# A change to a kernel

A Trainium2 kernel in raw Bass. Each change is traced through the code before it is run; then its result is given, and at the end why.

## The inputs

From the reference program:

~~~python
D_MODEL = 1024
BATCH = 1
SEQ = 512
DEPTH = 1
CHUNK = 64
Q_BLOCK = 128
D_CONV = D_MODEL // 2
CONV_WIDTH = 31
N_DIFF_HEADS = 4
DIFF_HEAD_DIM = 64
VALUE_HEAD_DIM = 2 * DIFF_HEAD_DIM
D_ATTN = N_DIFF_HEADS * VALUE_HEAD_DIM
D_IN = 2 * D_CONV + 3 * D_ATTN
REL_BUCKETS = 32
REL_MAX_DIST = 128
N_EXPERTS = 32
TOP_K = 4
D_FF = D_MODEL
SWIGLU_LIMIT = 7.0
SWIGLU_ALPHA = 1.702
MOE_BLOCK = 128
EPS = 1e-5
kernel_name = "hybrid_conv_diffattn_moe_block"
_drawn_inputs = setup_inputs
def setup_inputs(seed: int = 0) -> dict:
    key = jax.random.key(seed)
    ks = jax.random.split(key, 21)
    f32 = jnp.float32
    def nrm(k, shape, scale):
        return jax.random.normal(k, shape, f32) * scale
    return {
        "x": nrm(ks[0], (BATCH, SEQ, D_MODEL), 1.0),
        "norm_mix_g": 1.0 + nrm(ks[1], (DEPTH, D_MODEL), 0.02),
        "w_in": nrm(ks[2], (DEPTH, D_MODEL, D_IN), D_MODEL ** -0.5),
        "conv_w": nrm(ks[3], (DEPTH, CONV_WIDTH, D_CONV), CONV_WIDTH ** -0.5),
        "conv_b": nrm(ks[4], (DEPTH, D_CONV), 0.01),
        "conv_ln_g": 1.0 + nrm(ks[5], (DEPTH, D_CONV), 0.02),
        "conv_ln_b": nrm(ks[6], (DEPTH, D_CONV), 0.01),
        "q_norm_g": 1.0 + nrm(ks[7], (DEPTH, 2, DIFF_HEAD_DIM), 0.02),
        "k_norm_g": 1.0 + nrm(ks[8], (DEPTH, 2, DIFF_HEAD_DIM), 0.02),
        "lambda_qk": nrm(ks[9], (DEPTH, 4, DIFF_HEAD_DIM), 0.1),
        "subln_g": 1.0 + nrm(ks[10], (DEPTH, VALUE_HEAD_DIM), 0.02),
        "rel_bias": nrm(ks[11], (REL_BUCKETS, N_DIFF_HEADS), 0.5),
        "w_out": nrm(ks[12], (DEPTH, D_CONV + D_ATTN, D_MODEL), (D_CONV + D_ATTN) ** -0.5),
        "norm_ffn_g": 1.0 + nrm(ks[13], (DEPTH, D_MODEL), 0.02),
        "router_w": nrm(ks[14], (DEPTH, D_MODEL, N_EXPERTS), D_MODEL ** -0.5),
        "router_b": nrm(ks[15], (DEPTH, N_EXPERTS), 0.01),
        "w_gate_up": nrm(ks[16], (DEPTH, N_EXPERTS, D_MODEL, 2 * D_FF), D_MODEL ** -0.5),
        "b_gate_up": nrm(ks[17], (DEPTH, N_EXPERTS, 2 * D_FF), 0.01),
        "w_down": nrm(ks[18], (DEPTH, N_EXPERTS, D_FF, D_MODEL), D_FF ** -0.5),
        "b_down": nrm(ks[19], (DEPTH, N_EXPERTS, D_MODEL), 0.01),
    }
def setup_inputs(seed=0):
    import zlib
    import numpy as np
    out = dict(_drawn_inputs(seed))
    spreads = {}
    factors = {'conv_b': 3.393, 'conv_ln_b': 3.882, 'router_b': 3.047, 'b_gate_up': 8.0, 'b_down': 8.0}
    for name, (base, spread) in spreads.items():
        noise = np.random.default_rng([zlib.crc32(name.encode()), seed]).standard_normal(out[name].shape)
        drawn = base * np.exp(spread * noise) if base else spread * noise
        out[name] = __import__('jax').numpy.asarray(drawn.astype(out[name].dtype))
    for name, factor in factors.items():
        out[name] = (out[name] * factor).astype(out[name].dtype)
    return out
~~~

## The kernel

This version passes the check below. Parts that the changes do not touch are left out, as marked.

~~~python
import math
from contextlib import ExitStack
import concourse.bass as bass
from concourse import mybir
F32 = mybir.dt.float32
F32R = mybir.dt.float32r
I32 = mybir.dt.int32
U32 = mybir.dt.uint32
ALU = mybir.AluOpType
ACT = mybir.ActivationFunctionType
AX = mybir.AxisListType
P = 128
S, D = 512, 1024
T, KT = S // P, D // P
DC = 512
# ... lines 16 to 18 left out
E, TOPK, FF = 32, 4, 1024
# ... lines 20 to 30 left out
CW = 2048
RING, FRONT_RING, HI = 12, 6, 3
# ... lines 33 to 35 left out
UP, DOWN = 8, 4
# ... lines 37 to 53 left out
def build(nc, x, norm_mix_g, w_in, conv_w, conv_b, conv_ln_g, conv_ln_b, q_norm_g, k_norm_g,
# ... lines 55 to 57 left out
    with ctx:
        base = (nc.sbuf_base + 63) // 64 * 64
        def at(name, shape, dt, offset):
            return nc.alloc_sbuf_tensor_at(name, shape, dt, offset=base + offset)
        def sem(name):
            return ctx.enter_context(nc.semaphore(name))
# ... lines 64 to 66 left out
        c0 = (RING + HI) * CW * 4
        diag = at("diag", [P, PE_TAPS, P], F32, 4 * CW * 4)
        ident = at("ident", [P, P], F32, c0)
        tri = at("tri", [P, P], F32, c0 + 1024)
        inv_dc = at("inv_dc", [P, P], F32, c0 + 1536)
        ones = at("ones", [P, P], F32, c0 + 2048)
        tri_r = at("tri_r", [P, P], F32R, c0 + 512)
        ones_r = at("ones_r", [P, P], F32R, c0 + 1536)
# ... lines 75 to 86 left out
        eps, spare = vecs[:, 23:24], vecs[:, 29:30]
# ... lines 88 to 99 left out
        r0 = c0 + 7168
# ... lines 101 to 114 left out
        h1 = at("h1", [P, T, D], F32, r0)
# ... lines 116 to 131 left out
        qk_ss = at("qk_ss", [P, 2, 32], F32, c0 + 3072)
        qk_rstd = at("qk_rstd", [P, 2, 32], F32, c0 + 3328)
        att = at("att", [P, 2, 8], F32, c0 + 3584)
        inv_sum = at("inv_sum", [P, T * H], F32, c0 + 3648)
        hn = at("hn", [P, T, D], F32, r0 + 49152)
        hnT = at("hnT", [P, 2, KT * P], F32, r0 + 66048)
# ... lines 138 to 147 stand in the diff
        dest = at("dest", [P, T, TOPK], I32, k0 + 3456)
        payload = at("payload", [P, T, TOPK, 2], I32, k0 + 3520)
        idx8 = at("idx8", [P, 8], U32, k0 + 3776)
        top8 = at("top8", [P, T, 8], F32, k0 + 3808)
        f96 = at("f96", [P, 24], F32, k0 + 3936)
        slot0_i = at("slot0_i", [P, 4], I32, k0 + 4096)
# ... lines 154 to 156 left out
        pos = at("pos", [P, T, E], F32, r0 + 29696)
# ... lines 158 to 160 left out
        xg = at("xg", [P, D], F32, r0 + 16384)
# ... lines 162 to 164 left out
        aT_lo = at("aT_lo", [P, KT, P], F32R, r0 + 32768)
# ... lines 166 to 177 stand in the diff
        bias_rows = nc.dram_tensor("bias_rows", [H, P * REL], F32).ap()
        hn_rows = nc.dram_tensor("hn_rows", [S, D], F32).ap()
# ... lines 180 to 182 left out
        tab_loaded, gmix_loaded, small_loaded = sem("tab_loaded"), sem("gmix_loaded"), sem("small_loaded")
# ... lines 184 to 202 stand in the diff
        scores_done, max_ready, exp_done, pd_ready = (
# ... lines 204 to 211 left out
        out_done, h1_done, payload_made = sem("out_done"), sem("h1_done"), sem("payload_made")
        ss2_done, hn_ready, hnT_done, hnT_evac, logits_done = (
            sem("ss2_done"), sem("hn_ready"), sem("hnT_done"), sem("hnT_evac"), sem("logits_done"))
        top_ready, gate_exp, mask_ready, rank_done, pay_ready, rows_scattered = (
            sem("top_ready"), sem("gate_exp"), sem("mask_ready"), sem("rank_done"), sem("pay_ready"),
            sem("rows_scattered"))
        e96_ready, count_done, flag_ready, prefix_done, tables_ready, items_done, items_ready = (
            sem("e96_ready"), sem("count_done"), sem("flag_ready"), sem("prefix_done"), sem("tables_ready"),
            sem("items_done"), sem("items_ready"))
        bhl_hi, bhl_ready, bhl_moved, b_dn_loaded = sem("bhl_hi"), sem("bhl_ready"), sem("bhl_moved"), sem("b_dn_loaded")
# ... lines 222 to 228 left out
        lin_ready, sig_ready, act_ready = (
# ... lines 230 to 239 stand in the diff
        mask_copied = sem("mask_copied")
        out_stored = sem("out_stored")
# ... lines 242 to 253 left out
        MEAN, CENTRE, SQUARE, VARIANCE, DEVIATION, NORM, SILU, SPLIT, FIRST_TILE = 5, 5, 5, 6, 6, 7, 7, 8, 9
        TAPS_BESIDE = 5
# ... lines 256 to 261 stand in the diff
        FRONT_USES = [FRONT_SLOT.count(s) for s in range(RING)]
# ... lines 263 to 270 left out
        FIRST_HI = HI
# ... lines 272 to 274 left out
        def _(sp):
            for t in range(T):
                sp.dma_start(h1[:, t, :], x[t * P:(t + 1) * P, :]).then_inc(x_loaded[t], 16)
            for c in range(N_FRONT):
# ... lines 279 to 286 left out
                if c < 4:
                    first = (c % 2) * DC + (c // 2) * 256
# ... lines 289 to 295 left out
                sp.dma_start(ring[:, FRONT_SLOT[c], :].rearrange("p (k n) -> p k n", k=parts),
                             src.rearrange("(k p) n -> p k n", p=P)).then_inc(slot_loaded[FRONT_SLOT[c]], 16)
            def load_up(number, expert, k):
                sp.dma_start(ring[:, slot(number), :], w_gate_up[expert, k * P:(k + 1) * P, :]
                             ).then_inc(slot_loaded[slot(number)], 16)
            def load_down(number, expert, j):
# ... lines 302 to 307 stand in the diff
                    sp.wait_ge(hn_stored, 16 * T)
                if m == PER_ITEM - 2:
                    sp.wait_ge(bhl_ready, 2)
                if m == PER_ITEM - 1:
                    sp.wait_ge(bhl_moved, 16)
                if m >= PER_ITEM:
                    sp.wait_ge(chunk_used, chunk(0, m) - PER_ITEM + 1)
                elif m >= FRONT_RING:
                    last = max(c for c in range(N_FRONT) if FRONT_SLOT[c] == slot(m))
                    sp.wait_ge(chunk_used, last + 1)
# ... lines 318 to 321 left out
            sp.wait_ge(items_ready, 1)
# ... lines 323 to 344 left out
        def _(pool):
# ... lines 346 to 410 left out
            def gather(n, index):
# ... lines 412 to 417 left out
                pool.indirect_dma_start(
                    out=xg[:, :], out_offset=None, in_=hn_rows,
# ... lines 420 to 426 stand in the diff
                        in_=payload[:, t, j, :], in_offset=None, bounds_check=E * S - 1,
                        oob_is_err=False).then_inc(rows_scattered, 16)
            pool.wait_ge(logits_done, T)
            pool.wait_ge(bhl_ready, 2)
            pool.dma_start(b_hl[:, :], b_split[:, :]).then_inc(bhl_moved, 16)
# ... lines 432 to 438 left out
            pool.wait_ge(rows_scattered, 16 * T * TOPK)
# ... lines 440 to 448 left out
            def move_slots(b):
                steps = 4 * (b - 1)
                token, gate = slice(0, 1), slice(1, 2)
                COPY = nc.gpsimd.tensor_copy
                COPY(slots_moved[:, :, token], slots[:, 1:5, token]).then_inc(move_step, 1)
                COPY(slots_moved[:, :, gate].bitcast(F32), slots[:, 1:5, gate].bitcast(F32)).then_inc(move_step, 1)
                pool.wait_ge(move_step, steps + 2)
                pool.sem_inc(pool_passed, 1)
                COPY(slots[:, 0:4, token], slots_moved[:, :, token]).then_inc(move_step, 1)
                COPY(slots[:, 0:4, gate].bitcast(F32), slots_moved[:, :, gate].bitcast(F32)).then_inc(move_step, 1)
# ... lines 459 to 466 left out
            pool.wait_ge(first_slots[0], 16)
# ... lines 468 to 473 stand in the diff
            with pool.Fori(1, last) as b:
# ... lines 475 to 488 left out
        def _(act):
# ... lines 490 to 502 left out
            def hi_front(c):
                act.wait_ge(slot_loaded[FRONT_SLOT[c]], 16 * FRONT_SLOT[:c + 1].count(FRONT_SLOT[c]))
                if c >= HI:
                    act.wait_ge(chunk_used, c - HI + 1)
                nc.scalar.activation(whi[:, c % HI, :], ring[:, FRONT_SLOT[c], :], ACT.Copy).then_inc(hi_ready, 1)
# ... lines 508 to 578 left out
            qk_turned(1, 1)
# ... lines 580 to 585 stand in the diff
                act.wait_ge(max_ready, 2 * (i + 1))
# ... lines 587 to 590 left out
            def o_out(i):
# ... lines 592 to 594 left out
                act.wait_ge(inv_ready, i + 1)
                o = bank(VALUE_BANK + i % 2)[:, 0:DV]
                nc.scalar.activation(o_tok[:, qb, cols], o, ACT.Copy, scale=inv_sum[:, i:i + 1]).then_inc(o_evac, 1)
                nc.scalar.activation(o, o, ACT.Square, scale=inv_sum[:, i:i + 1],
                                     accum_out=so[:, i:i + 1]).then_inc(o_evac, 1)
            def square_centred():
                act.wait_ge(centred, 1)
                nc.scalar.activation(ln_tmp[:, :, :], acc[:, :, :], ACT.Square).then_inc(squared, 1)
            def deviation():
                act.wait_ge(var_done, 1)
                nc.scalar.activation(std[:, :], bank(SPARE_BANK), ACT.Sqrt, bias=eps).then_inc(std_done, 1)
            def silu():
# ... lines 607 to 609 left out
                                         scale=ln_g[:, c:c + 1]).then_inc(silu_done, 1)
# ... lines 611 to 617 stand in the diff
                if i == 0:
# ... lines 619 to 624 left out
                nc.scalar.activation(pdT[:, i % 2, 0:(qb + 1) * P], bank(TURN_BANK)[:, 0:(qb + 1) * P],
                                     ACT.Copy).then_inc(pdT_evac, 1)
# ... lines 627 to 630 left out
            if len(units) <= HI13:
                hi_front(13)
            o_out(len(units) - 1)
            act.wait_ge(o_evac, 2 * len(units))
            nc.scalar.activation(rstdo[:, :], so[:, :], ACT.Sqrt, bias=eps, scale=1.0 / DV).then_inc(o_std, 1)
# ... lines 636 to 649 stand in the diff
                act.wait_ge(act_step, T + t + 1)
                nc.scalar.activation(rstd2[:, t:t + 1], ss2[:, t:t + 1], ACT.Sqrt, bias=eps, scale=1.0 / D).then_inc(ss2_done, 1)
            def turned(t):
                act.wait_ge(hnT_done, t + 1)
                if t >= 2:
                    act.wait_ge(lgT_done, t - 1)
                nc.scalar.activation(hnT[:, t % 2, :], bank(0, 2), ACT.Copy).then_inc(hnT_evac, 1)
            def logits_out(t):
# ... lines 658 to 660 left out
                nc.scalar.activation(lgT[:, :], bank(LOGITS[t])[0:E, 0:P], ACT.Copy).then_inc(lgT_evac, 1)
# ... lines 662 to 664 left out
            def gates_exp(t):
                act.wait_ge(top_ready, t + 1)
                nc.scalar.activation(gates[:, t, 0:4], top8[:, t, 0:4], ACT.Exp, bias=gates[:, t, 4:5],
                                     accum_out=gates[:, t, 5:6]).then_inc(gate_exp, 1)
            def hi_item(body, number):
                act.wait_ge(slot_loaded[slot(number)], loads(body, number))
# ... lines 671 to 687 stand in the diff
            logits_out(2)
# ... lines 689 to 695 stand in the diff
            gates_exp(2)
            hi_item(0, 2)
            gates_exp(3)
            def xgT_out(n):
                for half in range(2):
                    act.wait_ge(xgT_done, 2 * n + half + 1)
                    nc.scalar.activation(xT_hi[:, half * 4:half * 4 + 4, :], bank(6 + half), ACT.Copy).then_inc(xgT_hi, 1)
# ... lines 703 to 715 left out
            def y_out(n, used, place=0):
# ... lines 717 to 719 left out
                nc.scalar.activation(y_sb[:, :], bank(4, 2), ACT.Copy,
                                     scale=slots[:, place, 1:2].bitcast(F32)).then_inc(y_ready, 1)
            def body(b, first=False):
# ... lines 723 to 729 left out
                for j in range(2):
                    hi_item(b, 2 * UP + j)
                sigmoid(b + 1)
                hi_item(b, 2 * UP + 2)
                xgT_out(b + 2)
                hi_item(b, 2 * UP + 3)
# ... lines 736 to 753 stand in the diff
# ... lines 754 to 765 left out
        def _(dve):
            steps = 0
            def link(ins):
                nonlocal steps
                steps += 1
                ins.then_inc(dve_step, 1)
                dve.wait_ge(dve_step, steps)
            TT = nc.vector.tensor_tensor
            TS = nc.vector.tensor_scalar
            STT = nc.vector.scalar_tensor_tensor
            COPY = nc.vector.tensor_copy
# ... lines 777 to 785 left out
            def lo_front(c):
                dve.wait_ge(hi_ready, c + 1)
                TT(wlo[:, FRONT_SLOT[c], :], ring[:, FRONT_SLOT[c], :], whi[:, c % HI, :].bitcast(F32),
                   ALU.subtract).then_inc(lo_ready, 1)
# ... lines 790 to 913 left out
            def centre():
                dve.wait_ge(mean_done, 1)
                TT(acc[:, :, :], acc[:, :, :], bank(SPARE_BANK).unsqueeze(1).to_broadcast([P, 4, S]), ALU.subtract).then_inc(centred, 1)
            def norm():
# ... lines 918 to 921 left out
            def conv_lo():
                dve.wait_ge(conv_hi, 1)
                TT(uT_lo[:, 0:4, :], ln_tmp[:, :, :], uT_hi[:, 0:4, :].bitcast(F32), ALU.subtract).then_inc(mix_conv, 1)
            def add_tile(j):
# ... lines 926 to 931 left out
                TT(h1[:, t, cols], bank(CONV_BANK[j]), h1[:, t, cols], ALU.add).then_inc(h1_conv, 1)
            def conv_end():
                conv(DVE_TAPS)
                add_pe_taps()
            def lam():
                dve.wait_ge(lam_exp, 1)
                link(TT(rlam[:, 1:2], lam2[:, 1:2], lam2[:, 0:1], ALU.subtract))
# ... lines 939 to 945 stand in the diff
                if i + 1 < len(units):
                    row_max(i + 1)
                if i > FIRST_TILE:
                    add_tile(i - FIRST_TILE - 1)
# ... lines 950 to 963 left out
            for t in range(T):
                cols = slice(t * P, (t + 1) * P)
                dve.wait_ge(oT_hi, t + 1)
                STT(out=uT_lo[:, 4:8, cols], in0=bank(t).rearrange("p (h c) -> p h c", h=H), scalar=sg,
                    in1=uT_hi[:, 4:8, cols].bitcast(F32), op0=ALU.mult, op1=ALU.subtract).then_inc(mix_attn, 1)
            lo_front(13)
            add_tile(2 * T - 1)
            def add_rest(t):
                if t < T - 1:
                    dve.wait_ge(out_done, t + 1)
                else:
                    dve.wait_ge(chunk_used, N_FRONT)
                if t == 0:
                    dve.wait_ge(h1_conv, 2 * T)
                TT(h1[:, t, :], bank(4 + 2 * (t % 2), 2), h1[:, t, :], ALU.add).then_inc(h1_done, 1)
            def normalise(t):
# ... lines 980 to 982 left out
# ... lines 983 to 992 stand in the diff
                link(nc.vector.max(out=top8[:, t, :], in_=lg[:, t, :]))
                TS(gates[:, t, 4:5], top8[:, t, 0:1], -1.0, None, ALU.mult).then_inc(top_ready, 1)
                link(nc.vector.max_index(out=idx8[:, :], in_max=top8[:, t, :], in_values=lg[:, t, :]))
                link(COPY(gates[:, t, 8:12], idx8[:, 0:4]))
                link(TT(ones_of, iota_e[:, :].unsqueeze(1).to_broadcast([P, TOPK, E]),
                        gates[:, t, 8:12].unsqueeze(2).to_broadcast([P, TOPK, E]), ALU.is_equal))
                link(nc.vector.tensor_reduce(out=mask[:, t, 0, :], in_=ones_of.rearrange("p j e -> p e j"),
                                             axis=AX.X, op=ALU.add))
                COPY(mask_r[:, t, :], mask[:, t, 0, :]).then_inc(mask_ready, 1)
                COPY(mask[:, t, 1:3, :], mask[:, t, 0:1, :].to_broadcast([P, 2, E])).then_inc(mask_copied, 1)
            def position(t):
                dve.wait_ge(rank_done, t + 1)
                if t == 0:
                    dve.wait_ge(e96_ready, 2)
                link(TT(pos[:, t, :], bank(RANKS[t])[:, 0:E], row_e[:, :], ALU.add))
                TS(sel_rows[:, t, :], place_no[:, 0, :], pos[:, t, 0:1], mask[:, t, 0, 0:1], ALU.is_equal,
                   ALU.mult).then_inc(rows_chosen, 1)
            def next_lists():
                for t in range(T):
# ... lines 1012 to 1035 stand in the diff
                   ALU.subtract).then_inc(lo_ready, 1)
            def split_xgT(n):
                for half in range(2):
# ... lines 1039 to 1069 stand in the diff
            lo_item(0, 1)
# ... lines 1071 to 1073 left out
            TS(slot0_i[:, 1:AHEAD], bank(4)[:, 497:496 + AHEAD], float(NOWHERE), None, ALU.add).then_inc(slot0_ready, 1)
# ... lines 1075 to 1079 left out
            def places():
                dve.wait_ge(prefix_done, 1)
                link(COPY(f96[0:96, 1:2], bank(4)[0:96, 128:129]))
                TS(f96[0:96, 4:20], iota_e[0:96, 0:16], f96[0:96, 1:2], f96[0:96, 0:1], ALU.is_equal,
                   ALU.mult).then_inc(tables_ready, 1)
                COPY(item_e[:, 0:E], iota_e[:, :]).then_inc(tables_ready, 1)
            def items():
                dve.wait_ge(items_done, 1)
                COPY(item_e[:, E:ITEMS], bank(5)[:, 128:144]).then_inc(tables_ready, 1)
                COPY(item_row_i[0:1, 0:E], row_e[0:1, :]).then_inc(tables_ready, 1)
                COPY(item_row_i[0:1, E:ITEMS], bank(5)[0:1, 160:176]).then_inc(tables_ready, 1)
                nc.vector.memset(item_row_i[0:1, ITEMS:PLACES], 0).then_inc(tables_ready, 1)
                for i in range(2):
                    TS(last_item_i[0:1, i:i + 1], bank(5)[0:1, 208:209], float(E - 1 - i), None, ALU.add).then_inc(tables_ready, 1)
                dve.wait_ge(flag_ready, 1)
                dve.wait_ge(tables_ready, 8)
                COPY(item_e_i[0:1, :], item_e[0:1, :]).then_inc(items_ready, 1)
# ... lines 1097 to 1118 left out
            def act_out(n):
# ... lines 1120 to 1123 left out
                STT(out=act_sb[:, :], in0=sig[:, :], scalar=SILU_LIMIT, in1=lin[:, :], op0=ALU.min,
                    op1=ALU.mult).then_inc(act_ready, 1)
            def body(b, first=False):
                if not first:
                    lo_item(b, UP + 0)
                if not first:
# ... lines 1130 to 1132 left out
                lo_item(b, UP + 3)
# ... lines 1134 to 1139 stand in the diff
                clip(b + 1)
                lo_item(b, 2 * UP + 2)
                split_xgT(b + 2)
                lo_item(b, 2 * UP + 3)
# ... lines 1144 to 1166 stand in the diff
            last = dve.value_load(last_item_i[0:1, 0:1], min_val=E - 1, max_val=ITEMS - 1)
# ... lines 1168 to 1176 left out
        def _(pe):
            MM = nc.tensor.matmul
# ... lines 1179 to 1198 left out
            for c in range(4):
# ... lines 1200 to 1205 left out
                for o in range(2):
                    if c == 1 and o == 1:
                        pe.wait_ge(brow_evac, 1)
                    for k in range(KT):
# ... lines 1210 to 1212 left out
                        ins = split_mm(bank(2 * c + o), W_hi[:, wc], W_lo[:, wc], uT_hi[:, k, :], uT_lo[:, k, :],
                                       first=(k == 0), last=(k == KT - 1))
# ... lines 1215 to 1224 left out
            for c in range(4, 10):
# ... lines 1226 to 1235 left out
                for o in range(4):
                    for kk in range(4):
                        k, cols = 4 * kh + kk, slice(o * P, (o + 1) * P)
                        wk = slice(kk * 512, (kk + 1) * 512)
                        ins = split_mm(bank(first_bank + o), uT_hi[:, k, cols], uT_lo[:, k, cols], W_hi[:, wk], W_lo[:, wk],
                                       first=(c % 2 == 0 and kk == 0), last=(c % 2 == 1 and kk == 3))
# ... lines 1242 to 1284 left out
            def half_rows(o, c, t, done):
                n, kh = W_OUT[c - 10]
                W_hi, W_lo = whi[:, c % HI, :], wlo[:, FRONT_SLOT[c], :]
                for kk in range(4):
                    k, cols, wk = 4 * kh + kk, slice(t * P, (t + 1) * P), slice(kk * 512, (kk + 1) * 512)
                    ins = split_mm(o, uT_hi[:, k, cols], uT_lo[:, k, cols], W_hi[:, wk], W_lo[:, wk],
                                   first=(kk == 0), last=(kk == 3))
# ... lines 1292 to 1304 left out
            beside = {MEAN: means, VARIANCE: variance}
# ... lines 1306 to 1347 left out
            def out_rows(t):
                pe.wait_ge(mix_attn, t + 1)
                if t == 1:
                    pe.wait_ge(h1_conv, 2 * T)
                if t >= 2:
                    pe.wait_ge(h1_done, t - 1)
                o = 4 + 2 * (t % 2)
                half_rows(bank(o), 12, t, chunk_used if t == T - 1 else None)
                if t == 0:
                    pe.wait_ge(lo_ready, N_FRONT)
                half_rows(bank(o + 1), 13, t, chunk_used if t == T - 1 else out_done)
# ... lines 1359 to 1373 left out
            def turn_lg(t):
                pe.wait_ge(lgT_evac, t + 1)
                nc.tensor.transpose(bank(LOGITS[t])[:, P:P + E], lgT[:, :], ident[0:E, 0:E]).then_inc(logits_done, 1)
            def ranks(t):
                if t == 0:
                    pe.wait_ge(mix_attn, T)
                if t == 1:
                    pe.wait_ge(rows_chosen, 1)
                for s in range(t):
                    pe.wait_ge(mask_ready, s + 1)
                    MM(bank(RANKS[t])[:, 0:E], ones_r[:, :], mask_r[:, s, :], start=(s == 0), stop=False)
                pe.wait_ge(mask_ready, t + 1)
                MM(bank(RANKS[t])[:, 0:E], tri_r[:, :], mask_r[:, t, :], start=(t == 0), stop=True).then_inc(rank_done, 1)
# ... lines 1387 to 1393 left out
            def first_rows(t):
                pe.wait_ge(rows_chosen, t + 1)
                pe.wait_ge(hn_ready, t + 1)
                if t == 0:
                    pe.wait_ge(h1_done, T)
                for half in range(2):
                    for k in range(4):
                        d = (half * 4 + k) * P
                        ins = MM(bank(6 + half)[:, k * P:(k + 1) * P], hn[:, t, d:d + P], sel_rows[:, t, :],
                                 start=(t == 0 and k == 0), stop=(t == T - 1 and k == 3))
                    if t == T - 1:
                        ins.then_inc(xgT_done, 1)
            out_rows(0)
            out_rows(1)
            turn_h1(0)
# ... lines 1409 to 1431 stand in the diff
                pe.wait_ge(slot0_ready, 1)
                for t in range(T):
                    ins = MM(bank(4)[0:96, 128:129], mask[:, t, :, :].rearrange("p r e -> p (r e)"), ones[:, 0:1],
                             start=(t == 0), stop=(t == T - 1))
                ins.then_inc(count_done, 1)
            def prefix():
                pe.wait_ge(flag_ready, 1)
                MM(bank(4)[0:96, 128:129], tri[0:96, 0:96], f96[0:96, 0:1], start=True, stop=True).then_inc(prefix_done, 1)
            def item_table():
                pe.wait_ge(tables_ready, 2)
                pe.wait_ge(e96_ready, 8)
                MM(bank(5)[:, 128:145], e96[:, :], f96[0:96, 4:21], start=True, stop=True)
# ... lines 1444 to 1452 stand in the diff
                if isinstance(n, int) and n < 2:
# ... lines 1454 to 1470 left out
            def use_up(body, number, k):
                pe.wait_ge(lo_ready, chunk(body, number) + 1)
                W_hi, W_lo = whi[:, hi_of(number), :], wlo[:, slot(number), :]
                for o in range(4):
                    cols = slice(o * 512, (o + 1) * 512)
                    ins = split_mm(bank(o), xT_hi[:, k, :], xT_lo[:, k, :], W_hi[:, cols], W_lo[:, cols],
                                   first=(k == 0), last=False)
                ins.then_inc(chunk_used, 1)
            def bias_up(n):
                pe.wait_ge(sel_up_ready, n + 1)
                for o in range(4):
                    rows = slice(2 * E * (o % 2), 2 * E * (o % 2 + 1))
# ... lines 1483 to 1493 stand in the diff
                W_hi, W_lo = whi[:, hi_of(number), :], wlo[:, slot(number), :]
                for kk in range(2):
                    k = 2 * j + kk
                    for o in range(2):
                        cols = slice(kk * D + o * 512, kk * D + (o + 1) * 512)
                        ins = split_mm(bank(4 + o), aT_hi[:, k, :], aT_lo[:, k, :], W_hi[:, cols], W_lo[:, cols],
                                       first=(k == 0), last=(k == KT - 1))
                ins.then_inc(chunk_used, 1)
            def body(b, first=False):
                for k in range(UP):
                    if k == 0:
                        pe.wait_ge(lin_ready, b + 1)
# ... lines 1506 to 1514 stand in the diff
                    use_down(b, 2 * UP + j, j)
            pe.wait_ge(xgT_ready, 2)
            for k in range(UP):
# ... lines 1518 to 1521 left out
                if k == 2:
# ... lines 1523 to 1540 stand in the diff
            last = pe.value_load(last_item_i[0:1, 0:1], min_val=E - 1, max_val=ITEMS - 1)
# ... lines 1542 to 1569 left out
~~~

## The check

Each version is built for the chip and then run in the instruction-level simulator with its race detector on. The run must end, and the outputs must be finite and agree with the reference within bounds. A version can fail by a data race, a semaphore race, a deadlock, NaN or inf, wrong values, a read of memory that it has not written, or a refusal by the build. The simulator fills memory that was never written with NaN and refuses most reads of bytes that still belong to an earlier tile.

## Change 1, to the kernel above

~~~diff
--- before.py
+++ after.py
@@ -138,10 +138,9 @@
         g_ffn = at("g_ffn", [P, D], F32, r0 + 74240)
         k0 = r0 + 78336
         lg = at("lg", [P, T, E], F32, k0)
-        onehj = at("onehj", [P, 2, TOPK, E], F32, c0 + 3072)
+        onehj = at("onehj", [P, T, TOPK, E], F32, r0 + 36864)
         lgT = at("lgT", [E, P], F32, r0 + 65536)
-        onehj_late = at("onehj_late", [P, 2, TOPK, E], F32, r0 + 74240)
-        prod = at("prod", [P, TOPK, E], F32, k0 + 1024)
+        prod = at("prod", [P, T, TOPK, E], F32, r0 + 38912)
         mask = at("mask", [P, T, 3, E], F32, k0 + 1536)
         mask_r = at("mask_r", [P, T, E], F32R, c0 + 5504)
         gates = at("gates", [P, T, 16], F32, k0 + 3200)
@@ -166,12 +165,13 @@
         lin = at("lin", [P, FF], F32, r0 + 40960)
         sig = at("sig", [P, FF], F32, r0 + 45056)
         b_raw = at("b_raw", [P, 2 * FF], F32, 4 * CW * 4)
-        b_dn = at("b_dn", [E, D], F32, r0 + 32768)
+        b_dn = at("b_dn", [3 * E, D], F32, r0 + 40960)
+        b_dhl = at("b_dhl", [3 * E, D], F32R, r0 + 32768)
         act_sb = at("act_sb", [P, FF], F32, r0 + 49152)
         y_sb = at("y_sb", [P, D], F32, r0 + 53248)
         b_hl = at("b_hl", [P, 2 * FF], F32R, r0 + 66048)
         b_split = at("b_split", [P, 2 * FF], F32R, 5 * CW * 4)
-        gateT = at("gateT", [E, T, P], F32, r0 + 57856)
+        gate_hl = at("gate_hl", [3 * E, T, P], F32R, r0 + 57856)
         psum = ctx.enter_context(nc.psum_tensor("psum", [P, 8 * 512], F32))
         def bank(i, n=1):
             return psum[:, i * 512:(i + n) * 512]
@@ -184,19 +184,18 @@
         g_ffn_loaded, braw_loaded = sem("g_ffn_loaded"), sem("braw_loaded")
         bias_stored, bias_loaded = sem("bias_stored"), sem("bias_loaded")
         table_filled, hn_stored = sem("table_filled"), sem("hn_stored")
-        consts, cast_step, dve_step, act_step = sem("consts"), sem("cast_step"), sem("dve_step"), sem("act_step")
+        consts, dve_step, act_step = sem("consts"), sem("dve_step"), sem("act_step")
         eps_set, xs_done, xT_done, uhi_done, u_ready = (
             sem("eps_set"), sem("xs_done"), sem("xT_done"), sem("uhi_done"), sem("u_ready"))
-        tab_ready, brow_done, brow_evac, bias_masked, bhi_done, bias_split = (
-            sem("tab_ready"), sem("brow_done"), sem("brow_evac"), sem("bias_masked"), sem("bhi_done"),
-            sem("bias_split"))
+        tab_ready, brow_done, brow_evac, bias_masked, = (
+            sem("tab_ready"), sem("brow_done"), sem("brow_evac"), sem("bias_masked"), )
         lam_sum, lam_exp = sem("lam_sum"), sem("lam_exp")
         hi_ready, lo_ready, chunk_used = sem("hi_ready"), sem("lo_ready"), sem("chunk_used")
         g_sig, conv_in, conv_dve = sem("g_sig"), sem("conv_in"), sem("conv_dve")
         cw_turned, cw_ready = sem("cw_turned"), sem("cw_ready")
         diag_ready, conv_pe, conv_sum = sem("diag_ready"), sem("conv_pe"), sem("conv_sum")
-        table_set, rstd1_root, rstd1_ready, qg_scaled, inv_ready = (
-            sem("table_set"), sem("rstd1_root"), sem("rstd1_ready"), sem("qg_scaled"), sem("inv_ready"))
+        table_set, rstd1_root, qg_scaled, inv_ready = (
+            sem("table_set"), sem("rstd1_root"), sem("qg_scaled"), sem("inv_ready"))
         qk_tile, qk_squared, v_evac, qk_std, qk_scaled = (
             sem("qk_tile"), sem("qk_squared"), sem("v_evac"), sem("qk_std"), sem("qk_scaled"))
         qkT_done, qkT_hi, qkT_ready = sem("qkT_done"), sem("qkT_hi"), sem("qkT_ready")
@@ -230,10 +229,11 @@
             sem("lin_ready"), sem("sig_ready"), sem("act_ready"))
         aT_done, aT_hi_done, aT_ready, y_ready = (
             sem("aT_done"), sem("aT_hi_done"), sem("aT_ready"), sem("y_ready"))
-        gd_ready, gdT_done, gdT_evac, bias_dn_done, bias_dn_added, bhl_one = (
-            sem("gd_ready"), sem("gdT_done"), sem("gdT_evac"), sem("bias_dn_done"), sem("bias_dn_added"),
+        gd_ready, gdT_done, bias_dn_done, bias_dn_added, bhl_one = (
+            sem("gd_ready"), sem("gdT_done"), sem("bias_dn_done"), sem("bias_dn_added"),
             sem("bhl_one"))
         pool_passed = sem("pool_passed")
+        bdn_hi, bdn_ready, gate_hi, gate_ready = sem("bdn_hi"), sem("bdn_ready"), sem("gate_hi"), sem("gate_ready")
         lgT_done, lgT_evac = sem("lgT_done"), sem("lgT_evac")
         rw_scaled = sem("rw_scaled")
         rows_chosen = sem("rows_chosen")
@@ -256,6 +256,7 @@
         CONV_BANK = [SPARE_BANK] * (2 * T - 1) + [7]
         PE_TAPS_BESIDE = (6, 7, 7, 7, 4)
         HI13 = FIRST_TILE + T
+        BIAS = FIRST_TILE + 1
         LOGITS, RANKS = (2, 4, 5, 0), (3, 3, 2, 5)
         units = [(qb, h) for qb in range(T) for h in range(H)]
         FRONT_SLOT = [0, 1, 2, 3, 4, 5, 0, 1, 2, 3, 0, 1, 2, 3]
@@ -302,6 +303,9 @@
                 src = w_down[expert, j * 2 * P:(j + 1) * 2 * P, :].rearrange("(k p) n -> p k n", p=P)
                 sp.dma_start(ring[:, slot(number), :].rearrange("p (k n) -> p k n", k=2),
                              src).then_inc(slot_loaded[slot(number)], 16)
+            sp.wait_ge(conv_sum, 1)
+            for part in range(4):
+                sp.dma_start(b_raw[part * E:(part + 1) * E, :], b_gate_up).then_inc(braw_loaded, 16)
             sp.wait_ge(pv_done, len(units))
             for m in range(2 * UP + DOWN):
                 if m == PER_ITEM - 3:
@@ -420,7 +424,7 @@
                     in_offset=bass.IndirectOffsetOnAxis(ap=index, axis=0), bounds_check=last_token,
                     oob_is_err=False).then_inc(xg_loaded, 16)
             def scatter_rows(t):
-                pool.wait_ge(pay_ready, t + 1)
+                pool.wait_ge(pay_ready, 1)
                 for j in range(TOPK):
                     pool.indirect_dma_start(
                         out=slot_table, out_offset=bass.IndirectOffsetOnAxis(ap=dest[:, t, j:j + 1], axis=0),
@@ -468,6 +472,9 @@
             pool.sem_inc(gates_ready, 1)
             for n in range(1, 4):
                 pool.wait_ge(first_slots[n], 16)
+            for t in range(T):
+                pool.wait_ge(bias_dn_added, t + 1)
+                pool.dma_start(out[t * P:(t + 1) * P, :], h1[:, t, :]).then_inc(out_stored, 16)
             pool.wait_ge(out_stored, 16 * T)
             pool.wait_ge(items_ready, 1)
             last = pool.value_load(last_item_i[0:1, 0:1], min_val=E - 1, max_val=ITEMS - 1)
@@ -580,6 +587,9 @@
             act.wait_ge(lam_sum, 1)
             nc.scalar.activation(lam2[:, :], lam2[:, :], ACT.Exp).then_inc(lam_exp, 1)
             qk_turned(1, 2)
+            def bias_high():
+                act.wait_ge(bhl_one, 1)
+                nc.scalar.activation(b_split[:, :], b_raw[:, :], ACT.Copy).then_inc(bhl_hi, 1)
             def exps(i):
                 qb, h = units[i]
                 nk = (qb + 1) * P
@@ -611,7 +621,7 @@
                 act.wait_ge(silu_done, 4)
                 nc.scalar.activation(uT_hi[:, 0:4, :], ln_tmp[:, :, :], ACT.Copy).then_inc(conv_hi, 1)
             beside = {1: lambda: hi_front(12),
-                      SQUARE: square_centred, DEVIATION: deviation, SILU: silu, HI13: lambda: hi_front(13)}
+                      SQUARE: square_centred, DEVIATION: deviation, SILU: silu, HI13: lambda: hi_front(13), BIAS + 1: bias_high}
             exps(0)
             for i in range(len(units)):
                 qb, h = units[i]
@@ -636,14 +646,10 @@
             act.wait_ge(mix_conv, 1)
             act.wait_ge(pd_ready, len(units))
             act.dma_start(g_ffn[:, :], norm_ffn_g.partition_broadcast(P)).then_inc(g_ffn_loaded, 16)
-            for part in range(4):
-                act.dma_start(b_raw[part * E:(part + 1) * E, :], b_gate_up).then_inc(braw_loaded, 16)
             for t in range(T):
                 act.wait_ge(oT_done, t + 1)
                 nc.scalar.activation(uT_hi[:, 4:8, t * P:(t + 1) * P], bank(t).rearrange("p (h c) -> p h c", h=H),
                                      ACT.Copy, scale=sg).then_inc(oT_hi, 1)
-            act.wait_ge(bhl_one, 1)
-            nc.scalar.activation(b_split[:, :], b_raw[:, :], ACT.Copy).then_inc(bhl_hi, 1)
             def root(t):
                 act.wait_ge(h1_done, t + 1)
                 nc.scalar.activation(hn[:, t, :], h1[:, t, :], ACT.Square, accum_out=ss2[:, t:t + 1]).then_inc(act_step, 1)
@@ -671,17 +677,15 @@
                 act.wait_ge(chunk_used, chunk(body, number) - HI + 1)
                 nc.scalar.activation(whi[:, hi_of(number), :], ring[:, slot(number), :], ACT.Copy).then_inc(hi_ready, 1)
             root(0)
+            turned(0)
             root(1)
-            turned(0)
             store(0)
+            turned(1)
             root(2)
             logits_out(0)
-            turned(1)
-            gates_exp(0)
-            nc.scalar.activation(spare, eps, ACT.Sqrt)
             store(1)
+            turned(2)
             root(3)
-            turned(2)
             logits_out(1)
             turned(3)
             store(2)
@@ -689,7 +693,9 @@
             store(3)
             logits_out(3)
             act.wait_ge(chunk_used, N_FRONT)
-            act.dma_start(b_dn[:, :], b_down).then_inc(b_dn_loaded, 16)
+            for part in range(3):
+                act.dma_start(b_dn[part * E:(part + 1) * E, :], b_down).then_inc(b_dn_loaded, 16)
+            gates_exp(0)
             gates_exp(1)
             hi_item(0, 0)
             hi_item(0, 1)
@@ -736,18 +742,18 @@
             xgT_out(0)
             hi_item(0, FIRST_HI)
             hi_item(0, FIRST_HI + 1)
-            for k in range(FIRST_HI + 2, UP):
+            for k in range(FIRST_HI + 2, UP - 1):
                 hi_item(0, k)
+            act.wait_ge(b_dn_loaded, 48)
+            nc.scalar.activation(b_dhl[:, :], b_dn[:, :], ACT.Copy).then_inc(bdn_hi, 1)
+            hi_item(0, UP - 1)
+            hi_item(0, UP + 0)
             act.wait_ge(gdT_done, 1)
             act.wait_ge(hn_stored, 16 * T)
-            nc.scalar.activation(gateT[:, :, :], bank(4)[0:E, :].rearrange("p (t c) -> p t c", t=T),
-                                 ACT.Copy).then_inc(gdT_evac, 1)
-            hi_item(0, UP + 0)
+            nc.scalar.activation(gate_hl[:, :, :], bank(4)[0:3 * E, :].rearrange("p (t c) -> p t c", t=T),
+                                 ACT.Copy).then_inc(gate_hi, 1)
             hi_item(0, UP + 1)
             sigmoid(0)
-            for t in range(T):
-                act.wait_ge(bias_dn_added, t + 1)
-                act.dma_start(out[t * P:(t + 1) * P, :], h1[:, t, :]).then_inc(out_stored, 16)
             xgT_out(1)
             body(0, first=True)
             act.wait_ge(items_ready, 1)
@@ -939,7 +945,15 @@
                 link(TS(rlam[:, 1:2], rlam[:, 1:2], LAMBDA_INIT, None, ALU.subtract))
                 qk_lo(1, 2)
                 qk_lo(1, 3)
-            beside = {MEAN - 1: conv_end, CENTRE: centre, NORM: norm, SPLIT: conv_lo, SPLIT + 1: lambda: lo_front(12)}
+            def one_more():
+                dve.wait_ge(braw_loaded, 64)
+                linear = b_raw[:, :].rearrange("p (f two) -> p two f", two=2)[:, 1, :]
+                TS(linear, linear, 1.0, None, ALU.add).then_inc(bhl_one, 1)
+            def bias_low(low):
+                dve.wait_ge(bhl_hi, 1)
+                TT(b_split[low, :], b_raw[low, :], b_split[low, :].bitcast(F32), ALU.subtract).then_inc(bhl_ready, 1)
+            beside = {BIAS: one_more, BIAS + 2: lambda: bias_low(slice(E, 2 * E)), BIAS + 3: lambda: bias_low(slice(3 * E, P)),
+                      MEAN - 1: conv_end, CENTRE: centre, NORM: norm, SPLIT: conv_lo, SPLIT + 1: lambda: lo_front(12)}
             row_max(0)
             lam()
             for i in range(len(units)):
@@ -983,10 +997,8 @@
                 link(nc.vector.reciprocal(rstd2[:, t:t + 1], rstd2[:, t:t + 1]))
                 STT(out=hn[:, t, :], in0=h1[:, t, :], scalar=rstd2[:, t:t + 1], in1=g_ffn[:, :],
                     op0=ALU.mult, op1=ALU.mult).then_inc(hn_ready, 1)
-            def chosen(t):
-                return onehj[:, t] if t < 2 else onehj_late[:, t - 2]
             def choose(t):
-                ones_of = chosen(t)
+                ones_of = onehj[:, t]
                 dve.wait_ge(logits_done, t + 1)
                 link(STT(out=lg[:, t, :], in0=bank(LOGITS[t])[:, P:P + E], scalar=rstd2[:, t:t + 1], in1=rb[:, :],
                          op0=ALU.mult, op1=ALU.add))
@@ -1012,24 +1024,34 @@
                     for e in range(1, AHEAD):
                         TS(sel0[:, t, e - 1, :], place_no[:, e, :], pos[:, t, e:e + 1], mask[:, t, 0, e:e + 1], ALU.is_equal,
                            ALU.mult).then_inc(sel0_ready, 1)
-            def place(t):
-                link(TT(prod[:, :, :], chosen(t), pos[:, t, :].unsqueeze(1).to_broadcast([P, TOPK, E]), ALU.mult))
-                link(nc.vector.tensor_reduce(out=gates[:, t, 12:16], in_=prod[:, :, :], axis=AX.X, op=ALU.add))
-                link(COPY(dest[:, t, :], gates[:, t, 12:16]))
-                dve.wait_ge(gate_exp, t + 1)
-                link(nc.vector.reciprocal(gates[:, t, 6:7], gates[:, t, 5:6]))
-                if t == 0:
-                    dve.wait_ge(payload_made, 1)
-                TS(payload[:, t, :, 1].bitcast(F32), gates[:, t, 0:4], gates[:, t, 6:7], None, ALU.mult).then_inc(pay_ready, 1)
-            def dense_gates(t):
-                dve.wait_ge(pay_ready, t + 1)
-                link(TT(prod[:, :, :], chosen(t),
-                        payload[:, t, :, 1].bitcast(F32).unsqueeze(2).to_broadcast([P, TOPK, E]), ALU.mult))
-                nc.vector.tensor_reduce(out=lg[:, t, :], in_=prod[:, :, :].rearrange("p j e -> p e j"),
-                                        axis=AX.X, op=ALU.add).then_inc(gd_ready, 1)
-                dve.wait_ge(gd_ready, t + 1)
-            COPY(tri_r[:, :], tri[:, :])
-            COPY(ones_r[:, :], ones[:, :])
+            def place():
+                link(TT(prod[:, :, :, :], onehj[:, :, :, :], pos[:, :, :].unsqueeze(2).to_broadcast([P, T, TOPK, E]), ALU.mult))
+                link(nc.vector.tensor_reduce(out=gates[:, :, 12:16], in_=prod[:, :, :, :], axis=AX.X, op=ALU.add))
+                link(COPY(dest[:, :, :], gates[:, :, 12:16]))
+                dve.wait_ge(gate_exp, T)
+                link(nc.vector.reciprocal(gates[:, :, 6:7], gates[:, :, 5:6]))
+                dve.wait_ge(payload_made, 1)
+                TT(payload[:, :, :, 1].bitcast(F32), gates[:, :, 0:4], gates[:, :, 6:7].to_broadcast([P, T, TOPK]),
+                   ALU.mult).then_inc(pay_ready, 1)
+            def dense_gates():
+                dve.wait_ge(pay_ready, 1)
+                link(TT(prod[:, :, :, :], onehj[:, :, :, :],
+                        payload[:, :, :, 1].bitcast(F32).unsqueeze(3).to_broadcast([P, T, TOPK, E]), ALU.mult))
+                link(nc.vector.tensor_reduce(out=mask[:, :, 0, :], in_=prod[:, :, :, :].rearrange("p t j e -> p t e j"),
+                                             axis=AX.X, op=ALU.add))
+                COPY(mask[:, :, 1:3, :], mask[:, :, 0:1, :].to_broadcast([P, T, 2, E])).then_inc(gd_ready, 1)
+            def down_bias_low():
+                dve.wait_ge(bdn_hi, 1)
+                low = slice(2 * E, 3 * E)
+                TT(b_dhl[low, :], b_dn[low, :], b_dhl[low, :].bitcast(F32), ALU.subtract).then_inc(bdn_ready, 1)
+            def gate_low():
+                dve.wait_ge(gate_hi, 1)
+                low = slice(E, 2 * E)
+                TT(gate_hl[low, :, :], bank(4)[low, :].rearrange("p (t c) -> p t c", t=T),
+                   gate_hl[low, :, :].bitcast(F32), ALU.subtract).then_inc(gate_ready, 1)
+            def add_down_bias(t):
+                dve.wait_ge(bias_dn_done, t + 1)
+                TT(h1[:, t, :], bank(4, 2), h1[:, t, :], ALU.add).then_inc(bias_dn_added, 1)
             def lo_item(body, number):
                 dve.wait_ge(hi_ready, chunk(body, number) + 1)
                 TT(wlo[:, slot(number), :], ring[:, slot(number), :], whi[:, hi_of(number), :].bitcast(F32),
@@ -1039,31 +1061,23 @@
                     dve.wait_ge(xgT_hi, 2 * n + half + 1)
                     TT(xT_lo[:, half * 4:half * 4 + 4, :], bank(6 + half).rearrange("p (k c) -> p k c", k=4),
                        xT_hi[:, half * 4:half * 4 + 4, :].bitcast(F32), ALU.subtract).then_inc(xgT_ready, 1)
-            def one_more():
-                dve.wait_ge(braw_loaded, 64)
-                linear = b_raw[:, :].rearrange("p (f two) -> p two f", two=2)[:, 1, :]
-                TS(linear, linear, 1.0, None, ALU.add).then_inc(bhl_one, 1)
-            def bias_low(low):
-                dve.wait_ge(bhl_hi, 1)
-                TT(b_split[low, :], b_raw[low, :], b_split[low, :].bitcast(F32), ALU.subtract).then_inc(bhl_ready, 1)
-            one_more()
+            COPY(tri_r[:, :], tri[:, :])
+            COPY(ones_r[:, :], ones[:, :])
             add_rest(0)
             normalise(0)
-            bias_low(slice(E, 2 * E))
             add_rest(1)
             normalise(1)
-            bias_low(slice(3 * E, P))
             add_rest(2)
             normalise(2)
+            add_rest(3)
             choose(0)
-            add_rest(3)
             normalise(3)
             position(0)
             choose(1)
+            position(1)
             choose(2)
-            position(1)
+            position(2)
             choose(3)
-            position(2)
             position(3)
             lo_item(0, 0)
             split_xgT(0)
@@ -1134,6 +1148,8 @@
                 pick(b + 1, sel_up, sel_up_ready, up_done)
                 for k in range(4, UP):
                     lo_item(b, UP + k)
+                    if first:
+                        add_down_bias(k - 4)
                 split_aT(b)
                 lo_item(b, 2 * UP + 0)
                 lo_item(b, 2 * UP + 1)
@@ -1144,23 +1160,18 @@
             lo_item(0, 3)
             flags()
             lo_item(0, 4)
-            place(0)
-            place(1)
+            place()
             places()
             lo_item(0, 5)
-            place(2)
-            place(3)
+            items()
+            dense_gates()
             lo_item(0, 6)
-            items()
-            for t in range(T):
-                dense_gates(t)
             pick(0, sel_up, sel_up_ready, None)
+            down_bias_low()
             lo_item(0, 7)
             lo_item(0, UP + 0)
+            gate_low()
             clip(0)
-            for t in range(T):
-                dve.wait_ge(bias_dn_done, t + 1)
-                TT(h1[:, t, :], bank(4 + 2 * (t % 2), 2), h1[:, t, :], ALU.add).then_inc(bias_dn_added, 1)
             split_xgT(1)
             lo_item(0, UP + 1)
             body(0, first=True)
@@ -1409,23 +1420,23 @@
             out_rows(2)
             logits(0)
             turn_h1(1)
+            out_rows(3)
             turn_lg(0)
-            out_rows(3)
-            ranks(0)
             turn_h1(2)
             logits(1)
             turn_h1(3)
             turn_lg(1)
+            ranks(0)
             logits(2)
             logits(3)
             turn_lg(2)
+            first_rows(0)
+            turn_lg(3)
             ranks(1)
-            turn_lg(3)
-            first_rows(0)
+            first_rows(1)
             ranks(2)
-            first_rows(1)
+            first_rows(2)
             ranks(3)
-            first_rows(2)
             first_rows(3)
             def counts():
                 pe.wait_ge(mask_copied, T)
@@ -1444,9 +1455,10 @@
                 MM(bank(5)[:, 160:177], r96[:, :], f96[0:96, 4:21], start=True, stop=True)
                 MM(bank(5)[:, 192:209], ones[0:96, :], f96[0:96, 4:21], start=True, stop=True).then_inc(items_done, 1)
             def turn_gates():
-                pe.wait_ge(gd_ready, T)
+                pe.wait_ge(gd_ready, 1)
                 for t in range(T):
-                    ins = nc.tensor.transpose(bank(4)[0:E, t * P:(t + 1) * P], lg[:, t, :], ident[:, :])
+                    ins = nc.tensor.transpose(bank(4)[0:3 * E, t * P:(t + 1) * P], mask[:, t, :, :].rearrange("p r e -> p (r e)"),
+                                              ident[:, :])
                 ins.then_inc(gdT_done, 1)
             def transpose_xg(n):
                 pe.wait_ge(xg_loaded, n * 16)
@@ -1483,11 +1495,14 @@
                     ins = MM(bank(o), sel_up[rows, :], b_hl[rows, o * 512:(o + 1) * 512], start=False, stop=True)
                 ins.then_inc(up_done, 1)
             def bias_down(t):
-                o = 4 + 2 * (t % 2)
-                if t >= 2:
-                    pe.wait_ge(bias_dn_added, t - 1)
+                if t == 0:
+                    pe.wait_ge(bdn_ready, 1)
+                    pe.wait_ge(gate_ready, 1)
+                    pe.wait_ge(items_ready, 1)
+                else:
+                    pe.wait_ge(bias_dn_added, t)
                 for n in range(2):
-                    ins = MM(bank(o + n), gateT[:, t, :], b_dn[:, n * 512:(n + 1) * 512], start=True, stop=True)
+                    ins = MM(bank(4 + n), gate_hl[:, t, :], b_dhl[:, n * 512:(n + 1) * 512], start=True, stop=True)
                 ins.then_inc(bias_dn_done, 1)
             def use_down(body, number, j):
                 pe.wait_ge(lo_ready, chunk(body, number) + 1)
@@ -1506,9 +1521,13 @@
                     if k == 6:
                         transpose_act(b)
                     use_up(b, UP + k, k)
+                    if first and 3 <= k < 3 + T:
+                        bias_down(k - 3)
                 bias_up(b + 1)
                 transpose_xg(b + 2)
                 pe.wait_ge(aT_ready, 2 * (b + 1))
+                if first:
+                    pe.wait_ge(bias_dn_added, T)
                 if not first:
                     pe.wait_ge(y_ready, b)
                 for j in range(DOWN):
@@ -1523,18 +1542,13 @@
                     counts()
                 if k == 3:
                     prefix()
-                if k == 5:
+                if k == 4:
                     item_table()
                 if k == 6:
                     turn_gates()
             pe.wait_ge(bhl_moved, 16)
             bias_up(0)
             pe.wait_ge(items_ready, 1)
-            pe.wait_ge(gdT_evac, 1)
-            pe.wait_ge(b_dn_loaded, 16)
-            for t in range(T):
-                bias_down(t)
-            pe.wait_ge(bias_dn_added, T)
             transpose_xg(1)
             pe.wait_ge(xgT_ready, 4)
             body(0, first=True)
~~~

### Trace

1. The hunks, in order:
 - Buffers: `onehj` and `prod` become [P,T,TOPK,E] at r0+36864 and r0+38912. `b_dn` becomes 96 rows at r0+40960, and `b_dhl` is new at r0+32768. `gateT` becomes `gate_hl` at r0+57856.
 - Semaphores: five names are removed and `bdn_hi, bdn_ready, gate_hi, gate_ready` are added.
 - `BIAS = 10`.
 - SP loads `b_raw` after `conv_sum`.
 - Pool: `scatter_rows` waits for `pay_ready` 1, and Pool now stores `out`.
 - ACT: `bias_high` moves beside unit 11. The order of root/turned/exp changes, three copies of `b_down` are loaded, and splits of b_dn and the gates are added.
 - DVE: `one_more` and `bias_low` move beside units. `place` and `dense_gates` are batched. The low splits are new, `add_down_bias` moves into body 0, and choose/position are reordered.
 - PE: reordered. `item_table` moves to k=4, `turn_gates` has 96 rows, and `bias_down` runs in body 0 on banks 4 and 5.

2. Does the early `b_raw` load hit `diag`? Both start at 4*CW*4. SP has `sp.wait_ge(conv_sum, 1)`, and `conv_end` runs `add_pe_taps()` at unit MEAN-1 = 4. The body of `add_pe_taps` is left out, so the exact increment cannot be read. The name and the place agree with diag being finished. The front ring uses slots 4 and 5 only for c=4 and c=5, and later front chunks use slots 0 to 3. Item loads come after `pv_done`. The load of m=10 still waits for `bhl_ready` 2 and m=11 for `bhl_moved`.

3. Can the moved bias split lock ACT and DVE? DVE runs `one_more` at unit 10 (`braw_loaded` 64 from four DMAs of 16). ACT runs `bias_high` at 11, and DVE runs `bias_low` at 12 and 13. Each waits on an earlier unit of the other engine. The ACT keys are 1, 5, 6, 7, 13, 11, and the DVE keys are 10, 12, 13, 4, 5, 7, 8, 9, so no key replaces another. `bhl_ready` reaches 2.

4. Is `uT` still read when `choose(0)` writes `onehj` at r0+36864? Before `choose(0)` DVE now runs `add_rest(3)`, which has `dve.wait_ge(chunk_used, N_FRONT)`. Both final `half_rows` of t=3 feed that count, so the reads of uT are complete. ACT has the same wait before loading `b_dn`. Whether `sel_rows` or `sel0` lies at r0+40960 is on left-out lines.

5. Does the new order at the router have a cycle?
 - ACT `turned(0)` needs `turn_h1(0)`, which needs `h1_done` 1. `root(1)` needs `h1_done` 2 from `add_rest(1)`, which needs `out_rows(1)`, earlier on PE.
 - `turned(1)` needs `turn_h1(1)`, after `out_rows(2)` and `logits(0)`, and the latter needs `hnT_evac` 1.
 - `turned(2)` follows `logits_out(0)`. PE's `turn_lg(0)` needs that evacuation before `turn_h1(2)`, and it is there.
 - `root(3)` needs `add_rest(3)`, after `out_rows(3)` with `h1_done` 2.
 - DVE `choose(0)` needs `turn_lg(0)`, which does not need `root(3)`.
 - `turned(3)` needs `turn_h1(3)`, and `turn_lg(1)` needs `logits_out(1)`, which precedes it.
 - No cycle.

6. Ranks and positions: `ranks(0)` needs `mask_ready` 1. `position(0)` yields `rows_chosen` 1, then PE runs `first_rows(0)`, `turn_lg(3)`, `ranks(1)`. `turn_lg(3)` needs `logits_out(3)`, behind `store(3)`, behind `hn_ready` 4. DVE's `normalise(3)` precedes `position(0)`. Then `position(1)`, `choose(2)`, `ranks(2)` (mask 3), `position(2)`, `choose(3)`, `ranks(3)` follow in turn. Bank reuse: RANKS[1]=3 waits for `rows_chosen` 1. Bank 2 held logits 0, read by `choose(0)`. Bank 5 held logits 2, read before `mask_ready` 3. Each closes.

7. Batched `place`: the largest pattern, `pos[:, :, :].unsqueeze(2).to_broadcast([P, T, TOPK, E])`, has three free dimensions with steps E, 0, 1. The Trainium skill on VectorE operands lists three 3-D patterns for tensor_tensor, with partitions carried apart in the channel count, so it fits. `gates[:, :, 6:7]` is [P,T,1], broadcast to four columns. `gate_exp` reaches T before ACT starts its hi items. `dest` is linked before `pay_ready`, so `pay_ready` 1 covers all four scatters.

8. `dense_gates` overwrites `mask` while counts might read it? `counts` increments `count_done`, and `flags()` runs before `place` on DVE. Its wait is on left-out lines, but the chain through `prefix` (PE, after `flag_ready`, after counts) and `places()`' `prefix_done` orders the PE reads as well. `gd_ready` comes once, from the last COPY, after linked steps. The transpose is 128x96 into 96 partitions and 4 x 128 columns of bank 4, one full bank.

9. `item_table` at k=4: it needs `tables_ready` 2 from `places()`, issued after `lo_item(0, 4)` and before `lo_item(0, 5)`. `places` needs `prefix_done` from k=3. `items()` needs `items_done` from k=4 and follows `lo_item(0, 5)`. `turn_gates` at k=6 needs `dense_gates`, before `lo_item(0, 6)`. `tables_ready` is 2+6 = 8. No cycle.

10. Down-bias split: `b_dhl` rows 0-63 are high and 64-95 are b minus high. `gate_hl` rows 0-31 are high, 32-63 low and 64-95 high. The product is gh·bh + gl·bh + gh·bl, as wanted. The DVE slices start at 64 and 32 on both inputs, so quadrants match. `lin` overlays `b_dn`: for ACT's read of `b_dn`, `clip(0)` follows `down_bias_low`, which waited for `bdn_hi`. `gate_hl` overlays `hn`: ACT waits for `gdT_done` and `hn_stored` 16T, and PE's reads in `first_rows` precede `gdT_done`.

11. `bias_down` by hand. PE k=3: `bias_down(0)` waits for `bdn_ready`, `gate_ready` and `items_ready`. These cover the reads of bank 4 by ACT and DVE and of bank 5 by `items()`. k=4: it waits for `bias_dn_added` 1, given by DVE after `lo_item(0, 12)`, which needs `bias_dn_done` 1 from k=3. k=6: `transpose_act(0)`, use_up, `bias_down(3)` on count 3. DVE adds the fourth after `lo_item(0, 15)`, before `split_aT(0)` overwrites `b_dhl` through `aT_lo`. `use_down` waits for `bias_dn_added` T. The Trainium skill on PSUM forbids two engines on one bank and quadrant at once; these counts serialise banks 4 and 5. The banks of `transpose_act` are left out. Since later bodies run it before `pe.wait_ge(y_ready, b)`, it most plausibly stays off banks 4 and 5.

12. Could Pool's new waits starve PE? PE needs gather 1 before body 0. The pool loop starts at b=1, immediately after the stores and `value_load`, so the first gather most plausibly sits in the left-out lines above. Gather 2 is read after the k loop, and `bias_dn_added` T needs only the k loop. The accumulation into `out` comes after `out_stored` 16T, and `h1` is read after `bias_dn_added`.

13. Removed names (`gdT_evac`, `cast_step` and others): every printed use is removed too.

14. No printed line yields a fault. The riskiest new access is `bias_down` on banks 4 and 5 inside body 0, closed by `pe.wait_ge(bias_dn_added, t)` and by the wait for T before `use_down`. The residual doubt is left-out addresses near r0+40960 and the banks of `transpose_act`. The forecast is a pass.

Verdict before the run: it passes the check (chance of passing: 82 in 100).

### Result

The version passed the check. It also gave the right result on a Trainium2 chip.

## Why change 1 passed

A near version read memory that it had not written, or went out of bounds:

~~~text
RuntimeError: Attempt to read data for sbuf tensor tri_r_57 (id: 14) accessed memory that's uninitialized
~~~

From that version to this one:

~~~diff
--- before.py
+++ after.py
@@ -188,5 +188,5 @@
         eps_set, xs_done, xT_done, uhi_done, u_ready = (
             sem("eps_set"), sem("xs_done"), sem("xT_done"), sem("uhi_done"), sem("u_ready"))
-        tab_ready, brow_done, brow_evac, bias_masked,  = (
+        tab_ready, brow_done, brow_evac, bias_masked, = (
             sem("tab_ready"), sem("brow_done"), sem("brow_evac"), sem("bias_masked"), )
         lam_sum, lam_exp = sem("lam_sum"), sem("lam_exp")
@@ -1062,4 +1062,6 @@
                     TT(xT_lo[:, half * 4:half * 4 + 4, :], bank(6 + half).rearrange("p (k c) -> p k c", k=4),
                        xT_hi[:, half * 4:half * 4 + 4, :].bitcast(F32), ALU.subtract).then_inc(xgT_ready, 1)
+            COPY(tri_r[:, :], tri[:, :])
+            COPY(ones_r[:, :], ones[:, :])
             add_rest(0)
             normalise(0)
~~~

The near version broke at the move of the two float32r constants. The change takes `COPY(tri_r[:, :], tri[:, :])` and `COPY(ones_r[:, :], ones[:, :])` from before `lo_item` and puts them ahead of `add_rest(0)`. They are the only printed writes under those names.

`ranks(t)` reads `tri_r` for each t and `ones_r` from t=1. The first, `ranks(0)`, waits for `mask_ready` 1. DVE raises that in `choose(0)`, later in the same strict-FIFO queue and after several `link` waits, so the copies precede the reads. `tri_r` occupies c0+512 to c0+1024, between `ident` and `tri`, and no printed tensor shares it. `ones_r` shares c0+1536 with `inv_dc`. The `means` and `variance` work sits beside units 5 and 6, before the copies; its bodies are left out, so that it is the last reader is likely.

The near version differs in code only by lacking both copies (the other hunk is spacing). Its message names `tri_r_57` as uninitialized. The reader is likely the `MM` in `ranks(0)`, the first printed use. The deciding rule is the check's: a plain matmul may not read memory never written. The kernel before the change had both copies ahead of its first `ranks` dependency.

The trace in hindsight. The forecast was right. One printed statement is false. Step 7 says that `gate_exp` reaches T before ACT starts its hi items, but ACT runs `hi_item(0, 0)` and `hi_item(0, 1)` before `gates_exp(2)`, and `hi_item(0, 2)` before `gates_exp(3)`. The slip is harmless: `place()` comes after `lo_item(0, 4)` on DVE, which needs a later hi item than `gates_exp(3)`, so its wait for `gate_exp` T closes no cycle. The trace omitted the deciding item: step 1 never lists the moved `tri_r` and `ones_r` copies, and step 6 follows `ranks(0)` through `mask_ready` without asking who writes its stationary operand. The recounts hold: `BIAS + 1` is 11, `tables_ready` reaches 8, `onehj` ends at r0+38912, `prod` ends at r0+40960, and `bias_down(3)` runs at k=6 on count 3.

Steps 2, 4, 8, 11 and 12 rested partly on left-out lines: `add_pe_taps`, the place of `sel_rows`, the wait in `flags`, the banks of `transpose_act` and the first gather. The pass, with the right result on a chip, shows no fault from these doubts in those runs. Step 14 chose another riskiest access than the near version's.

To carry over. When a change moves or regroups setup copies among helper definitions, list every operand that the matrix engine reads under its own name and find the write that remains before the first read, together with the semaphore that orders them.
